# A change to a kernel

A Trainium2 kernel in Tile. Each change is traced through the code before it is run; then its result is given, and at the end why.

## The inputs

From the reference program:

~~~python
D_MODEL = 1024
BATCH = 1
SEQ = 2048
DEPTH = 2
GRID_W = 64
CTX_LEN = 256
N_MIXERS = 2
RMS_EPS = 1e-6
RW_HEAD = 64
RW_WIDTH = D_MODEL
RW_HEADS = RW_WIDTH // RW_HEAD
W_LORA = 64
A_LORA = 64
RW_IN_COLS = 4 * RW_WIDTH + 2 * (W_LORA + A_LORA)
RW_MIX_COLS = 3 * RW_WIDTH + 2 * (W_LORA + A_LORA)
GN_EPS = 64e-5
DA_HEADS = 8
DA_HEAD = 64
DA_VHEAD = 2 * DA_HEAD
DA_QW = DA_HEADS * 2 * DA_HEAD
DA_VW = DA_HEADS * DA_VHEAD
DA_GW = DA_VW
DA_IN_COLS = 2 * DA_QW + DA_VW + DA_GW
SUBLN_EPS = 1e-5
ROPE_THETA = 10000.0
ROPE_FREQS = DA_HEAD // 4
Q_BLOCK = 128
N_A = (DEPTH + 1) // 2
N_B = DEPTH // 2
kernel_name = "hybrid_rwkv7_diffattn_prefix_flow_block"
_drawn_inputs = setup_inputs
def setup_inputs(seed: int = 0) -> dict:
    key = jax.random.key(seed)
    ks = jax.random.split(key, 26)
    f32 = jnp.float32
    nrm = lambda k, shape, s: jax.random.normal(k, shape, f32) * s
    D = D_MODEL
    return {
        "x": nrm(ks[0], (BATCH, SEQ, D), 1.0),
        "c": nrm(ks[1], (BATCH, D), 1.0),
        "ctx": nrm(ks[2], (BATCH, CTX_LEN, D), 1.0),
        "c_ctx": nrm(ks[3], (D,), 1.0),
        "ada_w": nrm(ks[4], (DEPTH, D, 3 * D), 0.5 * D ** -0.5),
        "ada_b": nrm(ks[5], (DEPTH, 3 * D), 0.02),
        "norm_g": 1.0 + nrm(ks[6], (DEPTH, D), 0.02),
        "rw_in": nrm(ks[7], (N_A, D, RW_IN_COLS), D ** -0.5),
        "rw_mu": jax.random.uniform(ks[8], (N_A, RW_MIX_COLS), f32),
        "rw_w0": jax.random.uniform(ks[9], (N_A, 2, RW_WIDTH), f32, minval=-6.0, maxval=-1.0),
        "rw_w2": nrm(ks[10], (N_A, 2, W_LORA, RW_WIDTH), 0.1 * W_LORA ** -0.5),
        "rw_a0": nrm(ks[11], (N_A, 2, RW_WIDTH), 0.1),
        "rw_a2": nrm(ks[12], (N_A, 2, A_LORA, RW_WIDTH), 0.1 * A_LORA ** -0.5),
        "rw_kk": 0.85 + nrm(ks[13], (N_A, RW_WIDTH), 0.05),
        "rw_ka": 1.0 + nrm(ks[14], (N_A, RW_WIDTH), 0.05),
        "rw_rk": nrm(ks[15], (N_A, RW_HEADS, RW_HEAD), 0.1),
        "rw_gn_g": 1.0 + nrm(ks[16], (N_A, RW_WIDTH), 0.02),
        "rw_gn_b": nrm(ks[17], (N_A, RW_WIDTH), 0.02),
        "rw_out": nrm(ks[18], (N_A, RW_WIDTH, D), RW_WIDTH ** -0.5),
        "da_in": nrm(ks[19], (N_B, D, DA_IN_COLS), D ** -0.5),
        "da_qn": 1.0 + nrm(ks[20], (N_B, DA_HEAD), 0.02),
        "da_kn": 1.0 + nrm(ks[21], (N_B, DA_HEAD), 0.02),
        "da_lam": nrm(ks[22], (N_B, 4, DA_HEAD), 0.1),
        "da_subln": 1.0 + nrm(ks[23], (N_B, DA_VHEAD), 0.02),
        "da_out": nrm(ks[24], (N_B, DA_VW, D), DA_VW ** -0.5),
    }
def setup_inputs(seed=0):
    import zlib
    import numpy as np
    out = dict(_drawn_inputs(seed))
    spreads = {}
    factors = {'norm_g': 6.375,
     'rw_w2': 63.92,
     'rw_a0': 7.344,
     'rw_a2': 7.547,
     'rw_gn_g': 64.0,
     'rw_gn_b': 64.0,
     'da_qn': 56.609,
     'da_kn': 64.0,
     'da_lam': 8.0,
     'da_subln': 64.0,
     'rw_kk': 8.0}
    for name, (base, spread) in spreads.items():
        noise = np.random.default_rng([zlib.crc32(name.encode()), seed]).standard_normal(out[name].shape)
        drawn = base * np.exp(spread * noise) if base else spread * noise
        out[name] = jnp.asarray(drawn.astype(out[name].dtype))
    for name, factor in factors.items():
        out[name] = (out[name] * factor).astype(out[name].dtype)
    return out
~~~

## The kernel

This version passes the check below. Parts that the changes do not touch are left out, as marked.

~~~python
import itertools
import math
from contextlib import ExitStack, contextmanager
import numpy as np
import concourse.bass as bass
import concourse.tile as tile
from concourse import mybir
from concourse.masks import make_identity
F32 = mybir.dt.float32
F32R = mybir.dt.float32r
I32 = mybir.dt.int32
AF = mybir.ActivationFunctionType
ALU = mybir.AluOpType
AX = mybir.AxisListType
PSUM = bass.MemoryType.PSUM
DRAM = bass.MemoryType.DRAM
D = 1024
NCTX = 256
NLAT = 2048
T = NCTX + NLAT
KT = 8
# ... lines 22 to 27 left out
def bcast(ap, dim, n):
    ap = ap.unsqueeze(dim)
    shape = list(ap.shape)
    shape[dim] = n
    return ap.broadcast_to(shape)
# ... lines 33 to 35 left out
def in_order(k, *engines):
# ... lines 37 to 39 left out
    last = {}
    for ins in k.nc.cur_bb.bb.instructions[start:]:
        if ins.engine in engines:
            if ins.engine in last:
                k.tc.add_manual_dep(
                    ins, last[ins.engine].name,
                    mybir.DependencyInfo(mybir.DependencyClass.NoSync, mybir.DependencyReason.DATA),
                    reason="issue order")
# ... lines 48 to 71 left out
    k.nc.vector.tensor_tensor(dst_l, ps, dst_h.bitcast(F32), op=ALU.subtract)
# ... lines 73 to 76 left out
def setup(k, st):
    nc, tc, I = k.nc, k.tc, k.I
# ... lines 79 to 83 left out
    with tc.tile_pool(name="p0", bufs=1) as p0, tc.tile_pool(name="p0w", bufs=3) as p0w, \
            tc.tile_pool(name="p0ps", bufs=2, space=PSUM) as pps:
        vecs = []
        for tag, lst in (("va", VEC_A), ("vb", VEC_B)):
            rows = p0.tile([128, 128], F32, name=f"rows_{tag}")
# ... lines 89 to 98 left out
            ps = pps.tile([128, 512], F32, name="ps")
# ... lines 100 to 115 left out
def modulation(k, layer, lo, hi, width, weights, acc, row, bank):
# ... lines 117 to 139 left out
    ps = bank()
# ... lines 141 to 146 left out
    cs = slice(4 * lo, 4 * hi)
# ... lines 148 to 163 left out
    for half in range(2):
# ... lines 165 to 168 left out
    ps = psum()
# ... lines 170 to 180 left out
GROUPS = (
# ... lines 182 to 189 left out
def phase1(k):
    nc, tc, I, S = k.nc, k.tc, k.I, k.S
    vec = k.vec
    with ExitStack() as st:
        pool = lambda name, bufs, **kw: st.enter_context(tc.tile_pool(name=name, bufs=bufs, **kw))
        xp = pool("p1x", 2)
# ... lines 196 to 234 left out
        bank = lambda pool, name: lambda: pool.tile([128, 512], F32, name=name)
# ... lines 236 to 249 left out
        with tc.tile_pool(name="p1a", bufs=3) as wa, tc.tile_pool(name="p1f", bufs=7) as xf:
            first = [prepare(i, xf, 4) for i in range(7)]
            acc = [uqb()]
            for j, _ in enumerate(modulation(k, 0, 0, 4, 4, lambda: wa.tile([128, 2048], F32, name="ada"), acc,
# ... lines 254 to 264 left out
        tiles = {i: prepare(i, xp, 0) for i in range(7, T // 128)}
        up = pool("p1u", 2)
        sp = pool("p1s", 1)
        def load_group(g):
            ew, loads, zeros, segs = GROUPS[g]
            for kt in range(KT):
                raw = (xp.tile([128, D], F32, name="x") if kt % 2 == 0 else
                       xp.tile([128, KT, 128], F32, name="ht").rearrange("p a b -> p (a b)"))
# ... lines 273 to 280 left out
        def weights():
            for col in columns:
# ... lines 283 to 287 left out
                ready.append((col, wH, wL))
                return
        def project(col):
            at, wH, wL = ready.pop()
            assert at == col
            weights()
            acc = [mmb() for _ in blocks]
            for kt in range(KT):
                for wt, ht, last in ((wH, hH, False), (wH, hL, False), (wL, hH, True)):
                    for a, (b0, b1) in zip(acc, blocks):
                        nc.tensor.matmul(a[:, :b1 - b0], wt[:, kt, :], ht[:, kt, b0:b1],
                                         start=(kt == 0 and wt is wH and ht is hH), stop=(kt == KT - 1 and last))
            return acc
        def shifted(acc, mi, name, bufs=None):
            U = up.tile([128, 772], F32, name="U")
            for a, (b0, b1) in zip(acc, blocks):
                nc.scalar.copy(U[:, b0:b1], a[:, :b1 - b0])
            m = up.tile([128, 768], F32, name=name, bufs=bufs)
            at = 0
            for c0, _, n in segs:
                sl = slice(at, at + n)
                nc.gpsimd.tensor_tensor(m[:, sl], U[:, c0 - 1:c0 - 1 + n], U[:, c0 + 1:c0 + 1 + n], op=ALU.add)
                nc.scalar.activation(U[:, c0:c0 + n], U[:, c0:c0 + n], AF.Copy, scale=omu[:, mi:mi + 1])
                nc.vector.scalar_tensor_tensor(m[:, sl], m[:, sl], hmu[:, mi:mi + 1], U[:, c0:c0 + n],
                                               op0=ALU.mult, op1=ALU.add)
                at += n
            return m
        def streams(d, g, p, pc, thw, tha, kk, km, rm, uks):
            nc.gpsimd.tensor_scalar(thw, thw, -HALF_DECAY, -HALF_DECAY, op0=ALU.mult, op1=ALU.add)
            cum, mk = (thw, smask[:, :768]) if d == 0 else (thw[:, ::-1], smask[:, 768:0:-1])
            nc.vector.tensor_tensor_scan(cum, mk, cum, 0.0, ALU.mult, ALU.add)
# ... lines 319 to 323 left out
            E2 = up.tile([128, 12, 64], F32, name="E2", bufs=1)
            nc.scalar.activation(E2, c3, AF.Exp, scale=-1.0)
            nc.vector.tensor_copy(k.dec[:, d, 12 * g:12 * g + 12, p], E1[:, :, 64] if d == 0 else E1[:, :, 0])
            QR = up.tile([128, 12, 2, 64], F32, name="QR")
            BK = up.tile([128, 12, 2, 64], F32, name="BK")
            nc.vector.tensor_tensor(QR[:, :, 0, :], v3(kk), excl, op=ALU.mult)
            nc.vector.tensor_tensor(QR[:, :, 1, :], v3(rm), incl, op=ALU.mult)
# ... lines 331 to 333 left out
            uks.append(uk)
            nc.vector.tensor_tensor(BK[:, :, 1 - d, :], v3(uk), E2, op=ALU.mult)
            nc.vector.scalar_tensor_tensor(E2, v3(tha), 1.0, E2, op0=ALU.add, op1=ALU.mult)
            nc.vector.scalar_tensor_tensor(BK[:, :, d, :], E2, 0.5, v3(kk), op0=ALU.mult, op1=ALU.mult)
            for t, nm in ((QR, "qr"), (BK, "bk")):
                yield lambda queue, t=t, nm=nm: queue.dma_start(
                    out=S[nm][d, 12 * g:12 * g + 12, :, p].rearrange("n c s t -> c n (s t)"),
                    in_=t.rearrange("c n s t -> c n (s t)"))
        w2s = []
        def lora_weights(p):
            cs = slice(p * 128, (p + 1) * 128)
            w2 = wp.tile([128, 4, 128], F32, name="w2r", bufs=1)
            for j, (nm, d) in enumerate((("rw_w2", 0), ("rw_w2", 1), ("rw_a2", 0), ("rw_a2", 1))):
                for half in range(2):
                    nc.sync.dma_start(out=w2[half * 64:half * 64 + 64, j, :], in_=I[nm][0, d, :, cs])
            w2H = wp.tile([128, 4, 128], F32R, name="w2H", bufs=1)
            w2L = wp.tile([128, 4, 128], F32R, name="w2L", bufs=1)
            split_evac(k, w2H, w2L, w2)
            w2s.append((w2H, w2L))
        gates, vtok = [None, None], None
        def bonus(p, pc, uks, rm, vm, gs, segs, out):
            nc.vector.tensor_tensor(uks[0], uks[0], uks[1], op=ALU.add)
# ... lines 356 to 366 left out
            for c0, t0, n in segs:
                sl = slice(at, at + n)
                nc.vector.scalar_tensor_tensor(bv[:, sl], bv[:, sl], hgb[:, pc], sg[:, c0:c0 + n],
                                               op0=ALU.add, op1=ALU.mult)
                nc.scalar.activation(sg[:, c0:c0 + n], sg[:, c0:c0 + n], AF.Copy, scale=hgg[:, pc])
                out.dma_start(out=S["sgg"][:, p, t0:t0 + n], in_=sg[:, c0:c0 + n])
                at += n
            out.dma_start(out=S["bv"][:, p, gs], in_=bv)
        pending = iter(())
        for g in range(len(GROUPS)):
            ew, _, _, segs = GROUPS[g]
# ... lines 378 to 386 left out
            for j, nm in enumerate(("w", "a")):
                acc = project(4 * D + 128 * j)
                if j == 1:
                    for _ in pending:
# ... lines 391 to 394 left out
                for d in range(2):
                    s = sp.tile([128, 768], F32R, name=f"st_{nm}{d}")
                    me, other = (slice(0, 64), slice(64, 128)) if d == 0 else (slice(64, 128), slice(0, 64))
                    nc.scalar.copy(s[me], m[me])
                    nc.vector.tensor_tensor(s[other], m[me], s[me].bitcast(F32), op=ALU.subtract)
                    lora[(nm, d)] = s
            def lora_out(d, j, w2H, w2L, p):
                nm, bias = (("w", hw0), ("a", ha0))[j]
                dst = up.tile([128, 768], F32, name=f"th{nm}", bufs=2)
                for b in range(2):
                    ps = uqb()
                    bs = slice(384 * b, 384 * b + 384)
                    for h, wt in enumerate((w2H, w2L)):
# ... lines 408 to 412 left out
            for p in range(NPAIR):
                pc = slice(p, p + 1)
                w2H, w2L = w2s.pop()
                acc = project(D + p * 128)
                km = shifted(acc, 8 + p, "km")
                sq = up.tile([128, 768], F32, name="kt", bufs=1)
                nc.scalar.activation(sq, km, AF.Square, scale=kkv[:, pc])
                thw = [lora_out(0, 0, w2H, w2L, p)]
                if p < len(nxt):
                    next(tiles[nxt[p]])
                acc = project(p * 128)
                for _ in pending:
# ... lines 425 to 428 left out
                for j in range(6):
                    nc.tensor.matmul(ps[:, 2 * j:2 * j + 2], sq[:, j * 128:(j + 1) * 128], bd2,
                                     start=(j == 0), stop=True, skip_group_check=True)
                ss = up.tile([128, 12], F32, name="ss")
                nc.vector.tensor_scalar(ss, ps[:, :12], 1e-12, None, op0=ALU.add)
                rsb = up.tile([128, 12, 64], F32, name="kt", bufs=1)
                rsqrt(k, up, ss, 12, "kk", out=rsb, spread=64)
                acc = project(2 * D + p * 128)
                vm = shifted(acc, 16 + p, "vm")
                thw.append(lora_out(1, 0, w2H, w2L, p))
                kk = up.tile([128, 768], F32, name="kk", bufs=1)
# ... lines 440 to 453 left out
                def by_token(vtok):
                    if p % 2 == 0:
                        vtok = up.tile([128, 6, 2, 2, 64], F32, name="vtok", bufs=1)
                    for b in range(2):
# ... lines 458 to 461 left out
                        nc.scalar.copy(vtok[:, 3 * b:3 * b + 3, :, p % 2, :],
                                       ps[:, :384].rearrange("p (j a v) -> p j a v", a=2, v=64))
                    if p % 2 == 1:
                        for a in range(2):
                            c0 = a * 512 + (p - 1) * 64
                            nc.sync.dma_start(out=S["v"][gs, c0:c0 + 128].rearrange("(j p) c -> p j c", p=128),
                                          in_=vtok[:, :, a].rearrange("p j q v -> p j (q v)"))
                    return vtok
                def second():
                    tha.append(lora_out(1, 1, w2H, w2L, p))
                    if p + 1 < NPAIR:
                        lora_weights(p + 1)
                    stores = list(streams(1, g, p, pc, thw[1], tha[1], kk, km, rm, uks))
                    late = stores[1:] if end else []
                    for store in stores[:len(stores) - len(late)]:
                        store(nc.sync)
                    return late
                if end:
                    by_token(vtok)
                    late = second()
                    pending = bonus(p, pc, uks, rm, vm, gs, segs, out)
                    next(pending)
                    next(pending)
                gacc = project(3 * D + p * 128)
                sg = up.tile([128, 772], F32, name="sg", bufs=1)
                for a, (b0, b1) in zip(gacc, blocks):
                    nc.scalar.activation(sg[:, b0:b1], a[:, :b1 - b0], AF.Tanh, scale=0.5)
                    nc.vector.scalar_tensor_tensor(sg[:, b0:b1], sg[:, b0:b1], 1.0, a[:, :b1 - b0],
                                                   op0=ALU.add, op1=ALU.mult)
                gates[p % 2] = sg
                if not end:
                    vtok = by_token(vtok)
                if p < len(nxt):
                    next(tiles[nxt[p]])
                if not end:
                    second()
                    pending = bonus(p, pc, uks, rm, vm, gs, segs, out)
                    next(pending)
        for _ in pending:
            pass
        for store in late:
            store(nc.scalar)
ORDER = (list(range(NCH)), list(range(NCTX // CH - 1, -1, -1)) + list(range(NCH - 1, NCTX // CH - 1, -1)))
def causal_masks(k, pool):
    nc = k.nc
    mk = pool.tile([128, 2, 64], F32, name="causalK")
    mp = pool.tile([128, 1, 64], F32, name="causalP")
    nc.vector.memset(mk, 1.0)
    nc.vector.memset(mp, 1.0)
    for half in range(2):
        for v, d, strict in ((mk[:, 0], 1 - half, True), (mk[:, 1], 1 - half, False), (mp[:, 0], half, False)):
            v = v[half * 64:half * 64 + 64]
            step = 1 if d == 0 else -1
            nc.gpsimd.affine_select(out=v, in_=v, pattern=[[step, 64]], base=-1 if strict else 0,
                                    channel_multiplier=-step, compare_op=ALU.is_ge, fill=0.0)
    return mk, mp
LEAD = 5
def phase2(k):
    nc, tc, S = k.nc, k.tc, k.S
    ident = k.ident
    LO, HI = slice(0, 64), slice(64, 128)
    half = (LO, HI)
    other = (HI, LO)
    with ExitStack() as st:
        pool = lambda name, bufs, **kw: st.enter_context(tc.tile_pool(name=name, bufs=bufs, **kw))
        cx = pool("p2x", 1)
# ... lines 528 to 544 stand in the diff
        ji = "p i j -> p j i"
        wide = [128, NPAIR, 2, 64]
        nch = getattr(k, "nchunk", NCH)
        def load(pool, name, nm, d, i):
            t = pool.tile(wide, F32, name=name)
# ... lines 550 to 564 stand in the diff
                        rows, p = half[ab], 4 * q + j
                        nc.tensor.matmul(f2(out[ab][(other if key else half)[d], j]), BK[d][rows, p, 1 - d if key else d],
                                         f2(QR[d][rows, p]), start=(j == 0), stop=True, skip_group_check=True)
            return out
        def scores_k(q, BK, QR, KS):
            for ab, ps in enumerate(products(q, BK, QR, True)):
                h0 = 8 * ab + 4 * q
                nc.vector.tensor_tensor(KS[:, h0:h0 + 4], ps, bcast(mk, 1, 4), op=ALU.mult)
        def scores_b(q, BK, QR, A, Pb, par):
            for ab, ps in enumerate(products(q, BK, QR, False)):
                h0 = 8 * ab + 4 * q
                nc.scalar.copy(A[:, 16 * par + h0:16 * par + h0 + 4], ps[:, :, 0])
                nc.vector.tensor_tensor(Pb[:, h0:h0 + 4], ps[:, :, 1], bcast(mp[:, 0], 1, 4), op=ALU.mult)
# ... lines 578 to 597 stand in the diff
            nc.vector.transpose(Tt[lanes(0)].rearrange(ji), N[lanes(0)].rearrange(ji))
            yield
            nc.vector.transpose(Tt[lanes(3)].rearrange(ji), N[lanes(3)])
            yield
            nc.vector.transpose(Dg[LO].rearrange(ji), N[LO])
            yield
# ... lines 604 to 610 stand in the diff
            for h in range(16):
                c = 16 * par + h
                for e, m, uc in parts:
                    nc.tensor.matmul(ps[m, h], A[e, c, uc], Tt[e, c], start=(h == 0), stop=True, skip_group_check=True)
            for e, m, uc in parts:
                nc.scalar.copy(Tt[m, cs], ps[m])
        def join(par):
# ... lines 618 to 625 stand in the diff
                c = 16 * par + h
                for e, m, uc in parts:
                    nc.tensor.matmul(ps[e, h], Tt[m, c], U[m, c, uc], start=(h == 0), stop=True, skip_group_check=True)
            for e, m, uc in parts:
                nc.scalar.copy(U[e, cs, uc], ps[e])
            yield
        def turned(d, BK, KB):
            out = [ch.tile([128, 4, 128], F32, name="chps") for _ in range(2)]
            for q, ps in enumerate(out):
# ... lines 635 to 731 stand in the diff
                more = m < nch
                par = m % 2
                def turn_keys(d):
                    if 0 <= i + 1 < nch:
                        KB[i + 1, d] = bt.tile(wide, F32, name=f"KB{d}")
                        turned(d, BT.pop((i + 1, d)), KB[i + 1, d])
                    if 0 <= i + 2 < nch:
                        BT[i + 2, d] = load(tp, "BT", "bk", d, i + 2)
                def fill():
                    if not more:
                        step(mods[1])
                    elif i < -1:
                        step(mods[0])
                        step(inv0)
                if i == -1:
                    for gen in (mods[0], inv0):
# ... lines 748 to 754 stand in the diff
                    for d in range(2):
                        QR[m + 1, d] = load(qp, "QR", "qr", d, m + 1)
                    BK[m + 1, 0] = load(bp, "BK", "bk", 0, m + 1)
# ... lines 758 to 784 stand in the diff
                    A.pop(group)
# ... lines 786 to 802 stand in the diff
                    BK[m + 1, 1] = load(bp, "BK", "bk", 1, m + 1)
                if even:
# ... lines 805 to 818 stand in the diff
    for k0 in range(0, KT, kts):
        raw = raw_pool.tile([128, kts, n], F32, name="wraw")
        k.nc.sync.dma_start(out=raw, in_=src[k0 * 128:(k0 + kts) * 128].rearrange("(a p) c -> p a c", p=128))
        split_evac(k, dst_h[:, k0:k0 + kts], dst_l[:, k0:k0 + kts], raw)
def matmul_split(k, ps, sH, sL, mH, mL, k0=0, k1=KT):
    for kt in range(k0, k1):
        for s, m, last in ((sH, mH, False), (sH, mL, False), (sL, mH, True)):
            k.nc.tensor.matmul(ps, s(kt), m(kt), start=(kt == 0 and s is sH and m is mH),
                               stop=(kt == KT - 1 and last))
READ = "B A A H M0 M1 A G N B R R M2 R N A M3 B N N"
def readout(k):
    nc, tc, S = k.nc, k.tc, k.S
    with ExitStack() as st:
        pool = lambda name, bufs, **kw: st.enter_context(tc.tile_pool(name=name, bufs=bufs, **kw))
        small = pool("p3z", 2)
        op = pool("p3o", 2)
        sp = pool("p3s", 2)
        xp = pool("p3x", 3)
        yp = pool("p3y", 2)
        gp = pool("p3g", 2)
        wps = [pool(f"p3w{half}", 1) for half in range(2)]
        hp = pool("p3h", 2)
        mm = pool("p3mm", 4, space=PSUM)
        tp = pool("p3t", 4, space=PSUM)
        mmb = lambda: mm.tile([128, 512], F32, name="mmps")
        tpb = lambda: tp.tile([128, 512], F32, name="tps")
        flat = lambda t: t.rearrange("p a b -> p (a b)")
        ab = lambda t: t.rearrange("p (a b) v -> p a b v", a=2)
        gates = k.gates
        wH, wL = ([wps[half].tile([128, KT, 512], F32R, name=name) for half in range(2)] for name in ("woH", "woL"))
        def rows(i, first):
            ts = slice(128 * i, 128 * i + 128)
            of = op.tile([128, 16, 64], F32, name="of")
            ob = op.tile([128, 16, 64], F32, name="ob")
            sgg = gp.tile([128, NPAIR, 128], F32, name="sgg")
            bv = gp.tile([128, NPAIR, 128], F32, name="bv")
            nc.sync.dma_start(out=flat(of), in_=S["o"][0, ts])
            nc.sync.dma_start(out=flat(ob), in_=S["o"][1, ts])
            (nc.vector if first else nc.gpsimd).tensor_tensor(of, of, ob, op=ALU.add)
            nc.sync.dma_start(out=sgg, in_=S["sgg"][:, :, ts])
            nc.sync.dma_start(out=bv, in_=S["bv"][:, :, ts])
            yield
            mean = small.tile([128, 16], F32, name="mean")
            nc.vector.tensor_reduce(mean, of, axis=AX.X, op=ALU.add)
            nc.vector.tensor_scalar(mean, mean, 1.0 / 64, None, op0=ALU.mult)
            nc.vector.tensor_tensor(of, of, bcast(mean, 2, 64), op=ALU.subtract)
            nc.scalar.activation(ob, of, AF.Square)
            yield
            var = stat.s[:, :16]
            nc.vector.tensor_reduce(var, ob, axis=AX.X, op=ALU.add)
            nc.vector.tensor_scalar(var, var, 1.0 / 64, 64e-5, op0=ALU.mult, op1=ALU.add)
            yield
            rstd = stat.y[:, :16]
            yn = flat(ob).rearrange("p (b c) -> p b c", c=128)
            nc.vector.tensor_tensor(yn.rearrange("p b (a v) -> p a b v", a=2), ab(of), ab(bcast(rstd, 2, 64)),
                                    op=ALU.mult)
            yield
            for half in range(2):
                hs = slice(4 * half, 4 * half + 4)
                ps = tpb()
                for j in range(4):
                    nc.tensor.transpose(ps[:, 128 * j:128 * j + 128], yn[:, 4 * half + j], k.ident)
                nc.vector.tensor_tensor(sgg[:, hs], ps.rearrange("p (a b) -> p a b", b=128), sgg[:, hs], op=ALU.mult)
                yield
            (nc.vector if first else nc.gpsimd).tensor_tensor(sgg, sgg, bv, op=ALU.add)
# ... lines 884 to 887 left out
        def product(i, yH, yL):
            which = 1 if 128 * i < NCTX else 0
            x = xp.tile([128, D], F32, name="x")
            nc.sync.dma_start(out=x, in_=src_rows(k, 128 * i, 128))
            def products():
                for half in range(2):
                    ps = mmb()
                    for k0 in range(0, KT, 4):
                        matmul_split(k, ps, lambda kt: yH[:, kt], lambda kt: yL[:, kt], lambda kt: wH[half][:, kt],
                                     lambda kt: wL[half][:, kt], k0, k0 + 4)
                        yield ps
            def sums(half, ps):
                cs = slice(512 * half, 512 * half + 512)
                t = sp.tile([128, 512], F32, name="gated")
                nc.vector.tensor_tensor(t, ps, gates[which][:, cs], op=ALU.mult)
                nc.gpsimd.tensor_tensor(x[:, cs], x[:, cs], t, op=ALU.add)
                if half == 1 and which == 0:
                    nc.sync.dma_start(out=S["x1"][128 * i - NCTX:128 * i - NCTX + 128], in_=x)
            def norms():
# ... lines 907 to 909 left out
                nc.vector.tensor_scalar(ss, ss, 1.0 / D, 1e-6, op0=ALU.mult, op1=ALU.add)
# ... lines 911 to 913 left out
                for half in range(2):
                    flip_half(k, 1, which, tpb, x, h, 0, half)
                    yield
                nc.sync.dma_start(out=S["ht"][:, :, 128 * i:128 * i + 128], in_=h)
            return products(), sums, norms()
        N = T // 128
        order = (1, 0, *range(2, N))
        todo = [rows(i, j == 0) for j, i in enumerate(order)]
        raws = {}
        def fetch(q):
            if q % 2 == 0:
                raws[q] = [k.raw.tile([128, 4, 256], F32, name="wraw") for _ in range(2)]
            else:
                raws[q] = [flat(k.raw.tile([128, KT, 128], F32, name="hraw")).rearrange("p (a c) -> p a c", c=256)
                           for _ in range(2)]
            for j, raw in enumerate(raws[q]):
                nc.sync.dma_start(out=raw, in_=k.I["rw_out"][0][512 * j:512 * j + 512, 256 * q:256 * q + 256]
                                  .rearrange("(a p) c -> p a c", p=128))
        def split(q):
            for j, raw in enumerate(raws.pop(q)):
                at = slice(4 * j, 4 * j + 4)
                cs = slice(256 * (q % 2), 256 * (q % 2) + 256)
                split_evac(k, wH[q // 2][:, at, cs], wL[q // 2][:, at, cs], raw)
        engines = (mybir.EngineType.PE, mybir.EngineType.DVE, mybir.EngineType.Activation, mybir.EngineType.Pool)
        step = lambda g: next(g, None)
# ... lines 939 to 942 left out
        def ahead(gen):
            stat.s = small.tile([128, 17], F32, name="stat")
            for _ in range(3):
                step(gen)
            for _ in roots(0, 16):
                pass
            step(gen)
        with in_order(k, *engines):
# ... lines 951 to 959 left out
            for _ in range(3):
                y = step(todo[0])
# ... lines 962 to 964 left out
        norms, last = none, None
        with in_order(k, *engines):
            for j in range(N + 1):
                nxt = todo[j + 1] if j + 1 < N else none
                after = todo[j + 2] if j + 2 < N else none
                stat.s = small.tile([128, 17], F32, name="stat")
                root = roots(0 if j + 2 < N else 16, 17 if j else 16)
                if j < N:
                    products, sums, following = product(order[j], *y)
# ... lines 974 to 976 left out
                for what in READ.split():
                    kind = what[0]
                    if kind == "A":
                        step(after)
                    elif kind == "B" and j + 1 < N:
                        y = step(nxt)
                    elif kind == "M":
                        ps[int(what[1]) // 2] = step(products)
                    elif kind == "G" and j < N:
                        sums(0, ps[0])
                    elif kind == "H" and last:
                        last()
                    elif kind == "N":
                        step(norms)
                    elif kind == "R":
                        step(root)
                step(norms)
                norms, last = following, lambda sums=sums, ps=ps: sums(1, ps[1])
                if N > j >= N - 4 and j % 2 == 0:
                    in_weights(k, k.early, k.ahead, (j - N + 4) // 2)
                if N > j >= N - 3 and j % 2 == 1:
                    k.rows.append(in_rows(k, NCTX + 128 * len(k.rows)))
def in_weights(k, pool, ready, n):
    if n % 2 == 0:
        ready.append([pool.tile([128, KT, 512], F32R, name=name) for name in ("wH", "wL")])
    wH, wL = (t[:, :, 256 * (n % 2):256 * (n % 2) + 256] for t in ready[-1])
    cs = slice(256 * (n % 16), 256 * (n % 16) + 256)
    split_weights(k, k.raw, wH, wL, k.I["da_in"][0][:, cs])
def in_rows(k, t0):
    raw = k.raw.tile([128, KT, 128], F32, name="hraw")
    k.nc.sync.dma_start(out=raw, in_=k.S["ht"][:, :, t0:t0 + 128])
# ... lines 1008 to 1010 left out
def rope_tables():
    rows = np.repeat(np.arange(NLAT // 64), 64).astype(np.float32)
    cols = np.tile(np.arange(64), NLAT // 64).astype(np.float32)
    inv = (np.float32(10000.0) ** (-np.arange(16, dtype=np.float32) / np.float32(16))).astype(np.float32)
    ang = np.stack([rows[:, None] * inv, cols[:, None] * inv], axis=1)[:, :, None, :]
# ... lines 1016 to 1018 left out
    out[1, NCTX:] = np.sin(ang) * np.array([1.0, -1.0], np.float32)[:, None]
    return out.reshape(2, T, 64)
def project1(k):
    nc, tc, I, S = k.nc, k.tc, k.I, k.S
    with ExitStack() as st:
        pool = lambda name, bufs, **kw: st.enter_context(tc.tile_pool(name=name, bufs=bufs, **kw))
# ... lines 1025 to 1027 left out
        rp = pool("p4t", 1)
        ep = pool("p4e", 4)
        mm = pool("p4mm", 6, space=PSUM)
        gains = {}
        for j, nm in enumerate(("da_qn", "da_kn")):
# ... lines 1033 to 1042 left out
        ready, count = k.ahead, itertools.count(2 * len(k.ahead))
        def weights():
            n = next(count)
            if n < 16 * T // GRP:
                in_weights(k, wp if n // 2 % 2 else k.early, ready, n)
        def store(c, t0, out):
            kind = "qqkkvvgg"[c]
            r0 = t0 - NCTX if kind in "qg" else t0
            nc.sync.dma_start(out=S[{"q": "q", "k": "k", "v": "v1", "g": "sg1"}[kind]]
                              [r0:r0 + 128, 512 * (c % 2):512 * (c % 2) + 512], in_=out)
        def normed(c, g, tab, pair):
            n = len(pair)
            sqs = []
            ss = ep.tile([128, 2, 8], F32, name="ss", bufs=2)
            for j, (i, ps) in enumerate(pair):
# ... lines 1058 to 1128 left out
QTL = NLAT // 128
# ... lines 1130 to 1133 left out
def attention(k):
    nc, tc, I, S = k.nc, k.tc, k.I, k.S
    with ExitStack() as st:
        pool = lambda name, bufs, **kw: st.enter_context(tc.tile_pool(name=name, bufs=bufs, **kw))
        cp = pool("p5c", 1)
        rp = pool("p5r", 2)
        kp = pool("p5k", 2)
        qp = pool("p5q", 3)
        pp = pool("p5p", 2)
# ... lines 1143 to 1145 left out
        sc = pool("p5sc", 1, space=PSUM)
# ... lines 1147 to 1159 left out
        heads = {}
# ... lines 1161 to 1183 left out
        def keys(h):
# ... lines 1185 to 1212 left out
        tiles = {}
        def scores(n, c, between):
            h, t = divmod(n, QTL)
            qh, ql = queries[n]
            cs = slice(128 * c, 128 * c + 128)
# ... lines 1218 to 1247 left out
        def values(n):
            h, t = divmod(n, QTL)
            H = heads[h]
            P0 = tiles.pop(n)[0]
            acc = pv.tile([128, 128], F32, name="pv")
            at = {}
            def transpose(b, eng):
                b0, b1 = BANKS[b]
                ps = tp.tile([128, 512], F32, name="tps")
                for c in range(b0, b1, 128):
                    nc.tensor.transpose(ps[:, c - b0:c - b0 + 128], P0[:, c:c + 128], k.ident)
                at[b] = ap.tile([128, 512], F32, name="at", bufs=4)
                (eng.copy if eng is nc.scalar else eng.tensor_copy)(at[b][:, :b1 - b0], ps[:, :b1 - b0])
            def product(b):
                b0, b1 = BANKS[b]
                for c in range(b0, b1, 128):
                    nc.tensor.matmul(acc, at[b][:, c - b0:c - b0 + 128], H.v[:, c // 128], start=(c == 0),
                                     stop=(c == T - 128))
            def close():
                nc.vector.tensor_copy(H.o[:, t], acc)
            def square():
                sq = sp.tile([128, 128], F32, name="sq", bufs=1)
                nc.scalar.activation(sq, H.o[:, t], AF.Square, accum_out=H.ss[:, t:t + 1])
            return transpose, product, close, square
        def readout1(h, t0, t1):
# ... lines 1273 to 1285 left out
            for c in range(t0, t1, 4 if t0 == 0 else 2):
                cs = slice(c, c + (4 if t0 == 0 else 2))
                eng = nc.gpsimd
# ... lines 1289 to 1294 left out
        N = nh * QTL
        load_head(0)
        for _ in keys(0):
            pass
        qs = [query(n) for n in range(N)]
        for _ in qs[0]:
            pass
        for _ in qs[1]:
# ... lines 1303 to 1309 left out
        with in_order(k, mybir.EngineType.PE, mybir.EngineType.DVE, mybir.EngineType.Activation, mybir.EngineType.Pool):
            for n in range(N + 2):
# ... lines 1312 to 1318 left out
                joint = combine(n - 1, *zs.pop(n - 1)) if 1 <= n <= N else none
# ... lines 1320 to 1366 left out
def finish(k):
    nc, tc, S = k.nc, k.tc, k.S
    with ExitStack() as st:
# ... lines 1370 to 1373 left out
        xp = pool("p6x", 5)
# ... lines 1375 to 1379 left out
        def rows(i):
# ... lines 1381 to 1395 left out
        def products(group, n, before):
            for half in range(2):
                cs = slice(512 * half, 512 * half + 512)
# ... lines 1399 to 1412 left out
        def weights(q):
            cs = slice(256 * q, 256 * q + 256)
            split_weights(k, wr, wH[:, :, cs], wL[:, :, cs], k.I["da_out"][0][:, cs])
        weights(0)
        first = [(i, rows(i)) for i in range(4)]
# ... lines 1418 to 1422 left out
SCRATCH = {
# ... lines 1424 to 1438 left out
def block(tc, ins, out):
    with ExitStack() as st:
        k = Ctx()
        k.nc, k.tc, k.I, k.out = tc.nc, tc, ins, out
        dram = st.enter_context(tc.tile_pool(name="scratch", bufs=1, space=DRAM))
        k.S = {name: dram.tile(shape, F32, name=f"s_{name}") for name, shape in SCRATCH.items()}
# ... lines 1445 to 1472 left out
~~~

## The check

Each version is built for the chip and then run in the instruction-level simulator with its race detector on. The run must end, and the outputs must be finite and agree with the reference within bounds. A version can fail by a data race, a semaphore race, a deadlock, NaN or inf, wrong values, a read of memory that it has not written, or a refusal by the build. The simulator fills memory that was never written with NaN and refuses most reads of bytes that still belong to an earlier tile. Tile gives a tile its slot at its first write; tiles of one tag take their slots in the order in which the code first writes them, while other ready work may be reordered; a deadlock over slots is found when the kernel is built. The race detector takes semaphore waits and drains, with what follows from them, as order. Queue order serves between TensorE's matmuls and transposes, except in the row-tile case below; on another engine it does not order a compute instruction's write after an earlier compute instruction's read, whatever the distance. It also counts as data races, when nothing orders them, two engines on one PSUM bank and 32-partition quadrant, reads included; two matmuls from different row tiles of one tiling mode into one bank and quadrant; and two Pool instructions in which different Q7 cores both read or both write the same 16 partitions, the cores being counted from each operand's start partition. A wait on an engine's compute instruction covers its earlier compute instructions. Most reads of SBUF or PSUM bytes last written under another tensor's name are refused, padding included.

## Change 1, to the kernel above

~~~diff
--- before.py
+++ after.py
@@ -528,17 +528,18 @@
         ip = pool("p2i", 1)
         qp = pool("p2q", 2 * (LEAD + 1))
         kp = pool("p2k", LEAD)
-        pp = pool("p2p", LEAD)
+        pp = pool("p2p", LEAD + 1)
         bp = pool("p2b", 3)
         tp = pool("p2t", 2)
         bt = pool("p2bt", 1)
         rp = pool("p2r", 2)
-        sc = pool("p2sc", 2, space=PSUM)
-        xo = pool("p2xo", 1, space=PSUM)
-        ch = pool("p2ch", 2, space=PSUM)
+        xp = pool("p2xp", 2, space=PSUM)
+        op = pool("p2op", 1, space=PSUM)
+        ch = pool("p2ch", 4, space=PSUM)
         Tt = cx.tile([128, 32, 32], F32, name="Tt")
         Dg = cx.tile([128, 32, 32], F32, name="Dg")
         U = cx.tile([128, 32, 64], F32, name="U")
+        RU = cx.tile([128, 16, 64], F32, name="RU")
         St = cx.tile([128, 2, NPAIR, 64], F32, name="St")
         seen = cx.tile([128, 1], F32, name="seen")
         f2 = lambda ap: ap.rearrange("p a b -> p (a b)")
@@ -550,15 +551,13 @@
             nc.sync.dma_start(out=t, in_=S[nm][d, ORDER[d][i]])
             return t
         def values(i):
-            RS = []
+            RV = rp.tile([128, 16, 64], F32, name="RV")
             for d in range(2):
-                t = rp.tile([128, 16, 64], F32, name=f"RS{d}")
                 n = ORDER[d][i]
-                nc.sync.dma_start(out=t[other[d]], in_=S["v"][64 * n:64 * n + 64].rearrange("t (h v) -> t h v", v=64))
-                RS.append(t)
-            return RS
+                nc.sync.dma_start(out=RV[other[d]], in_=S["v"][64 * n:64 * n + 64].rearrange("t (h v) -> t h v", v=64))
+            return RV
         def products(q, BK, QR, key):
-            out = [sc.tile([128, 4, 2, 64], F32, name="scps") for _ in range(2)]
+            out = [ch.tile([128, 4, 2, 64], F32, name="chps") for _ in range(2)]
             for j in range(4):
                 for d in range(2):
                     for ab in range(2):
@@ -578,20 +577,23 @@
         lanes = lambda g: slice(32 * g, 32 * g + 32)
         def invert(A, eng):
             N = ip.tile([128, 32, 32], F32, name="N", bufs=2)
+            def eliminate(eng, m0, m1):
+                for m in range(m0, m1):
+                    t = ip.tile([128, 31 - m, m], F32, name="rank1")
+                    eng.tensor_tensor(t, bcast(N[:, m + 1:32, m], 2, m), bcast(N[:, m, 0:m], 1, 31 - m), op=ALU.mult)
+                    eng.tensor_tensor(N[:, m + 1:32, 0:m], N[:, m + 1:32, 0:m], t, op=ALU.subtract)
+                    if eng is nc.vector and m % 5 == 0:
+                        yield N
             for g in range(4):
                 c0 = 32 * (g % 2)
                 out = N[lanes(g)] if g < 2 else N[lanes(g)].rearrange(ji)
                 nc.vector.transpose(out, A[lanes(g), :, c0:c0 + 32].rearrange("p c t -> p t c"))
                 if g < 3:
-                    yield
+                    yield N
+            yield from eliminate(nc.vector, 1, 5)
+            yield from eliminate(eng, 5, 31)
             nc.gpsimd.affine_select(out=N, in_=N, pattern=[[1, 32], [-1, 32]], base=-1, channel_multiplier=0,
                                     compare_op=ALU.is_ge, fill=0.0)
-            for m in range(1, 31):
-                t = ip.tile([128, 31 - m, m], F32, name="rank1")
-                eng.tensor_tensor(t, bcast(N[:, m + 1:32, m], 2, m), bcast(N[:, m, 0:m], 1, 31 - m), op=ALU.mult)
-                eng.tensor_tensor(N[:, m + 1:32, 0:m], N[:, m + 1:32, 0:m], t, op=ALU.subtract)
-                if eng is nc.vector and m % 5 == 0:
-                    yield
             nc.gpsimd.memset(N.rearrange("p i j -> p (i j)")[:, 0:1024:33], -1.0)
             yield N
         def unpack(N):
@@ -604,7 +606,7 @@
             nc.vector.transpose(Dg[HI].rearrange(ji), N[HI].rearrange(ji))
             yield
         parts = ((slice(0, 32), slice(32, 64), slice(32, 64)), (slice(96, 128), slice(64, 96), slice(0, 32)))
-        joint = lambda: (sc if more else ch).tile([128, 16, 32], F32, name="scps" if more else "chps")
+        joint = lambda: ch.tile([128, 16, 32], F32, name="chps")
         def join_rows(A, par):
             cs = slice(16 * par, 16 * par + 16)
             ps = joint()
@@ -618,8 +620,7 @@
             cs = slice(16 * par, 16 * par + 16)
             for g in range(4):
                 r = lanes(g)
-                nc.vector.tensor_scalar(U[r, cs, 32 * (g % 2):32 * (g % 2) + 32], Dg[r, cs], -1.0, None,
-                                        op0=ALU.mult)
+                nc.scalar.mul(U[r, cs, 32 * (g % 2):32 * (g % 2) + 32], Dg[r, cs], -1.0)
             yield
             ps = joint()
             for h in range(16):
@@ -635,97 +636,90 @@
                 for j in range(4):
                     nc.tensor.transpose(ps[:, j], f2(BK[:, 4 * q + j]), ident)
                 nc.scalar.copy(KB[:, 4 * q:4 * q + 4], ps.rearrange("p j (a c) -> p j a c", a=2))
-        def chain(i, QR, KS, Pb, RS, KB):
+        def chain(i, QR, KS, Pb, RV, KB):
             last = i + 1 == NCH
             par = i % 2
-            px = [[xo.tile([128, 8, 64], F32, name=f"x{ab}{d}") for d in range(2)] for ab in range(2)]
-            for p in range(8):
-                for ab in range(2):
+            add = lambda out, lhsT, rhs, start, stop: nc.tensor.matmul(out, lhsT, rhs, start=start, stop=stop,
+                                                                        skip_group_check=True)
+            heads = [(p, ab, 8 * ab + p) for p in range(8) for ab in range(2)]
+            px = [xp.tile([128, 8, 64], F32, name="xps") for _ in range(2)]
+            po = [op.tile([128, 8, 64], F32, name=f"ops{ab}") for ab in range(2)]
+            for p, ab, h in heads:
+                for slot, (t, rows) in enumerate(((px, half), (po, other))):
                     for d in range(2):
-                        h = 8 * ab + p
-                        nc.tensor.matmul(px[ab][d][:, p], f2(KS[other[d], h]), RS[d][other[d], h], start=(p == 0),
-                                         stop=False, skip_group_check=True)
-            nc.vector.tensor_copy(seen, px[1][1][:, 7, 0:1])
+                        add(t[ab][rows[d], p], KS[other[d], h, slot], RV[other[d], h], p == 0, False)
+            nc.vector.tensor_copy(seen, po[1][:, 7, 0:1])
             before = nc.cur_bb.bb.instructions[-1]
             yield
-            QR = both(QR, i)
-            for d in range(2):
+            for slot, (t, rows) in enumerate(((px, half), (po, other))):
                 for p in range(8):
+                    for d in range(2):
+                        for ab in range(2):
+                            add(t[ab][rows[d], p], QR[i, d][half[ab], p, slot], St[half[ab], d, p], False, slot == 0)
+                            if before:
+                                k.tc.add_manual_dep(
+                                    nc.cur_bb.bb.instructions[-1], before.name,
+                                    mybir.DependencyInfo(mybir.DependencyClass.Sync, mybir.DependencyReason.DATA),
+                                    reason="other rows of the array have added to the same banks")
+                                before = None
+                if slot == 0:
                     for ab in range(2):
-                        nc.tensor.matmul(px[ab][d][:, p], f2(QR[d][half[ab], p]), St[half[ab], d, p], start=False,
-                                         stop=False, skip_group_check=True)
-                        if (d, p, ab) == (0, 0, 0):
-                            k.tc.add_manual_dep(
-                                nc.cur_bb.bb.instructions[-1], before.name,
-                                mybir.DependencyInfo(mybir.DependencyClass.Sync, mybir.DependencyReason.DATA),
-                                reason="other rows of the array have added to the same banks")
-                for ab in range(2):
-                    nc.scalar.copy(RS[d][half[d], 8 * ab:8 * ab + 8], px[ab][d][LO])
-            yield
+                        nc.scalar.copy(RU[:, 8 * ab:8 * ab + 8], px[ab])
+            yield
+            if not last:
+                pS = [xp.tile([128, 8, 64], F32, name="xps") for _ in range(2)]
+                for p, ab, h in heads:
+                    for d in range(2):
+                        add(pS[d][half[ab], p], KB[i, d][other[d], p, ab], RV[other[d], h], p == 0, False)
             pa = [ch.tile([128, 8, 64], F32, name="chps") for _ in range(2)]
             for ab in range(2):
                 for p in range(8):
                     for d in range(2):
                         h = 8 * ab + p
-                        nc.tensor.matmul(pa[ab][half[d], p], U[half[d], 16 * par + h], RS[d][half[d], h], start=(p == 0),
-                                         stop=True, skip_group_check=True)
-            for d in range(2):
-                for ab in range(2):
-                    nc.scalar.mul(RS[d][half[d], 8 * ab:8 * ab + 8], pa[ab][half[d]], -1.0)
+                        add(pa[ab][half[d], p], U[half[d], 16 * par + h], RU[half[d], h], p == 0, True)
+                nc.scalar.mul(RU[:, 8 * ab:8 * ab + 8], pa[ab], -1.0)
             yield
             if not last:
-                KB = both(KB, i)
+                for p, ab, h in heads:
+                    for d in range(2):
+                        add(pS[d][half[ab], p], KB[i, d][half[d], p, ab], RU[half[d], h], False, True)
                 for d in range(2):
-                    ps = ch.tile([128, 8, 64], F32, name="chps")
-                    for p in range(8):
-                        for ab in range(2):
-                            nc.tensor.matmul(ps[half[ab], p], KB[d][:, p, ab], RS[d][:, 8 * ab + p], start=(p == 0),
-                                             stop=True, skip_group_check=True)
-                    nc.vector.tensor_tensor(St[:, d], ps, St[:, d], op=ALU.add)
+                    nc.vector.tensor_tensor(St[:, d], pS[d], St[:, d], op=ALU.add)
                     nc.vector.tensor_tensor(St[:, d], St[:, d], bcast(k.dec[:, d, ORDER[d][i]], 2, 64), op=ALU.mult)
-            yield
             for ab in range(2):
                 for p in range(8):
                     for d in range(2):
                         h = 8 * ab + p
-                        nc.tensor.matmul(px[ab][d][HI, p], Pb[half[d], h], RS[d][half[d], h], start=False, stop=True,
-                                         skip_group_check=True)
-                for d in range(2):
-                    nc.scalar.copy(RS[d][other[d], 8 * ab:8 * ab + 8], px[ab][d][HI])
+                        add(po[ab][other[d], p], Pb[half[d], h], RU[half[d], h], False, True)
+                nc.scalar.copy(RV[:, 8 * ab:8 * ab + 8], po[ab])
             for d in range(2):
                 n = ORDER[d][i]
                 (nc.sync if i + 2 < NCH else nc.scalar).dma_start(
-                    out=S["o"][d, 64 * n:64 * n + 64].rearrange("t (h v) -> t h v", v=64), in_=RS[d][other[d]])
+                    out=S["o"][d, 64 * n:64 * n + 64].rearrange("t (h v) -> t h v", v=64), in_=RV[other[d]])
             yield
         step = lambda g: next(g, None)
         none = iter(())
         mk, mp = causal_masks(k, cx)
-        QR, KS, Pb, BK, BT, RS, KB, A = {}, {}, {}, {}, {}, {}, {}, {}
+        QR, KS, Pb, BK, BT, RV, KB, A = {}, {}, {}, {}, {}, {}, {}, {}
         for d in range(2):
             BK[0, d], QR[0, d] = load(bp, "BK", "bk", d, 0), load(qp, "QR", "qr", d, 0)
         nc.gpsimd.memset(St, 0.0)
         nc.gpsimd.memset(U[32:64, :, 0:32], 0.0)
         nc.gpsimd.memset(U[64:96, :, 32:64], 0.0)
         both = lambda t, i: [t[i, d] for d in range(2)]
-        turn = itertools.cycle((("RS0", rp), ("RS1", rp)))
         def spare():
-            name, pool = next(turn)
-            return pool.tile([128, D], F32, name=name)
+            return rp.tile([128, D], F32, name="RV")
         def free():
             return bp.tile([128, D], F32, name="BK")
-        banks = itertools.cycle(f"x{ab}{d}" for ab in range(2) for d in range(2))
         def modulations(parts, space, pool, name):
-            bank = lambda: pool.tile([128, 512], F32, name=name())
+            bank = lambda: pool.tile([128, 512], F32, name=name)
             for layer, lo, hi in parts:
                 yield from modulation(k, layer, lo, hi, 2, space, {lo // 4: bank()}, lambda: space()[0:2, :512], bank)
         mods = [none, none]
         if k.mod:
-            mods = [modulations(((0, 4, 6), (1, 4, 6)), spare, xo, lambda: next(banks)),
-                    modulations(((1, 0, 4),), free, sc, lambda: "scps")]
+            mods = [modulations(((0, 4, 6), (1, 4, 6)), spare, xp, "xps"),
+                    modulations(((1, 0, 4),), free, op, "ops0")]
         inv0, unp, joins, N, chains = none, none, [none, none], {}, {}
-        def first(A):
-            for N[0] in invert(A, nc.vector):
-                yield
         with in_order(k, mybir.EngineType.PE, mybir.EngineType.DVE, mybir.EngineType.Activation, mybir.EngineType.Pool):
             for m in range(nch + LEAD):
                 i, g = m - LEAD, m // 2
@@ -748,7 +742,7 @@
                         for _ in gen:
                             pass
                 if 0 <= i + 1 < nch:
-                    RS[i + 1] = values(i + 1)
+                    RV[i + 1] = values(i + 1)
                 c = chains.pop(i, none)
                 step(c)
                 if m + 1 < nch:
@@ -758,27 +752,38 @@
                 group = (i + 1) // 2
                 even = i >= -1 and i % 2 == 1 and i + 1 < nch
                 odd = i >= 0 and i % 2 == 0
+                if more:
+                    KS[m] = kp.tile([128, 16, 2, 64], F32, name="KS")
+                    Pb[m] = pp.tile([128, 16, 64], F32, name="Pb")
+                    if par == 0:
+                        A[g] = ip.tile([128, 32, 64], F32, name="A", bufs=2)
+                    args = both(BK, m), both(QR, m)
+                    keys = [lambda q=q: scores_k(q, *args, KS[m]) for q in range(2)]
+                    rest = [lambda q=q: scores_b(q, *args, A[g], Pb[m], par) for q in range(2)]
+                    order = rest + keys if par else keys + rest
+                else:
+                    order = [lambda: None] * 4
                 if even:
                     unp = unpack(N.pop(group))
                     joins = [join(0), join(1)]
                 if odd:
                     step(joins[0])
-                if more:
-                    KS[m] = kp.tile([128, 16, 2, 64], F32, name="KS")
-                    scores_k(0, both(BK, m), both(QR, m), KS[m])
+                order[0]()
                 fill()
                 if even:
                     step(unp)
                 step(c)
-                if more:
-                    scores_k(1, both(BK, m), both(QR, m), KS[m])
+                order[1]()
                 fill()
+                if more and par == 1:
+                    inv = invert(A[g], nc.gpsimd if g else nc.vector)
+                    N[g] = step(inv)
                 if even:
                     step(unp)
                 step(c)
                 fill()
-                step(c)
-                fill()
+                if more and par == 1:
+                    step(inv)
                 if even:
                     for w in range(2):
                         join_rows(A[group], w)
@@ -786,17 +791,15 @@
                 if odd:
                     step(joins[1])
                     step(joins[1])
-                if more:
-                    if par == 0:
-                        A[g] = ip.tile([128, 32, 64], F32, name="A", bufs=2)
-                    Pb[m] = pp.tile([128, 16, 64], F32, name="Pb")
-                    scores_b(0, both(BK, m), both(QR, m), A[g], Pb[m], par)
+                order[2]()
                 if even:
                     step(unp)
+                if more and par == 1:
+                    step(inv)
                 turn_keys(0)
                 fill()
+                order[3]()
                 if more:
-                    scores_b(1, both(BK, m), both(QR, m), A[g], Pb[m], par)
                     for d in range(2):
                         del BK[m, d]
                 if m + 1 < nch:
@@ -805,14 +808,14 @@
                     step(unp)
                     step(joins[0])
                 if 0 <= i + 1 < nch:
-                    chains[i + 1] = chain(i + 1, QR, KS.pop(i + 1), Pb.pop(i + 1), RS.pop(i + 1), KB)
+                    chains[i + 1] = chain(i + 1, QR, KS.pop(i + 1), Pb.pop(i + 1), RV.pop(i + 1), KB)
                     step(chains[i + 1])
                 turn_keys(1)
                 if more and par == 1:
                     if g == 0:
-                        inv0 = first(A[0])
+                        inv0 = inv
                     else:
-                        for N[g] in invert(A[g], nc.gpsimd):
+                        for _ in inv:
                             pass
 def split_weights(k, raw_pool, dst_h, dst_l, src, kts=4):
     n = src.shape[1]
~~~

### Trace

1. The hunks in order.
 - Pools: `pp` goes from LEAD to LEAD+1 buffers. PSUM pools `sc` 2, `xo` 1 and `ch` 2 become `xp` 2, `op` 1 and `ch` 4. New SBUF tile `RU` [128,16,64].
 - `values`: one `RV` tile replaces RS0 and RS1, with each direction's v in its own partition half. `products` draws from `ch`/"chps".
 - `invert`: elimination moves into `eliminate`, and the first four trips are on Vector. The affine_select moves after it.
 - `joint` always uses `ch`. The negation in `join` moves to Scalar.
 - `chain`: px (tag xps), po (tags ops0 and ops1), pS (xps) and pa (chps). Key and state products are reordered.
 - Modulation: scratch tiles take tag "RV". The accumulators take "xps" for mods[0] and "ops0" for mods[1].
 - Loop: scores go through `order`, one step(c)/fill pair is gone, and `inv` is stepped in pieces.

2. PSUM total. Before, sc had 2 banks, xo 4 tags × 1 and ch 2, giving 8. After, xps has 2, ops0 and ops1 1 each, and chps 4, giving 8. A [128,8,64] F32 tile is 2 KiB per partition, exactly one bank. The total fits.

3. SBUF growth. `RU` adds 4 KiB and one `Pb` slot adds 4 KiB. Dropping the second RS tag at 2 buffers frees 8 KiB. The net is 0 within these pools.

4. Row tiles into px and po. KS products use rows other[d] and write px[ab][half[d]] and po[ab][other[d]]. QR products use rows half[ab] in the same banks, so an ordering wait is needed. `nc.vector.tensor_copy(seen, po[1][:, 7, 0:1])` reads what the last KS matmuls wrote (p=7, ab=1, slot 1), over both halves. The first QR matmul has a Sync dependency on it. A wait on PE's late instruction covers its earlier ones, so all KS matmuls are done. `before = None` limits the edge to the first, and PE issues the rest after it. Closed.

5. Pb products into po. They use rows half[d] and write po[ab][other[d]], last written by QR slot 1 from rows half[ab]. Does anything wait in between? Each Pb matmul reads RU, written by `nc.scalar.mul(RU..., pa[ab], -1.0)`. That reads pa, whose matmuls come after the QR slot 1 ones on PE. The wait therefore covers them.

6. pS. The first group writes pS[d][half[ab]] from rows other[d] and the second from rows half[d]. The second reads RU after the pa multiply, and pa is issued after the first group. Within the first group, each bank d sees only one row tile. Start flags: p==0 starts each (d, ab) quadrant pair once, before p=1..7 there. The px slots are free by then because `nc.scalar.copy(RU..., px[ab])` is their last read. Sound.

7. Values. RV[other[d]] holds v and RU[half[d]] holds u. The old full-row `KB[d][:, p, ab]` product is the sum of the two row-half products, and pS has both. The final `nc.scalar.copy(RV[:, ...], po[ab])` puts output rows other[d] where the DMA reads them. The arithmetic agrees.

8. invert. Trip m reads N[:, m+1:32, m] and N[:, m, 0:m] and writes N[:, m+1:32, 0:m], all strictly lower. Zeroing the upper triangle afterwards instead of before changes nothing. The g=3 transpose is followed by `eliminate` without a yield, so all four lanes are written before it reads. For g=0, `inv0 = inv` carries on, drained at i == -1 before unpack. No fault.

9. mods[0] on xps. It is stepped for i < -1 and drained at i == -1 (m=4). The first chain is built at the end of m=4. So at most two of its tiles use the 2 slots, and no px is alive. The scratch tag "RV" is likewise free of `values` until the drain, since `RV[i + 1] = values(i + 1)` follows it.

10. mods[1] on ops0. `fill()` does `if not more: step(mods[1])`, so it runs for m = nch..nch+4, where i = nch-5..nch-1. Chains still run in all five. Does chain use ops0 there? `po = [op.tile(..., name=f"ops{ab}") ...]` makes ops0 the tag of po[0], and `op` has bufs=1, one slot. Before the change this generator used `sc`, which no chain touched, and `joint` moved to `ch` in the tail precisely to leave it alone.

11. Trip m = nch by hand. At the end of m-1, chain i's first step wrote po[0], which takes the ops0 slot. At the top of m, step(c) adds the QR products and copies px, and po[0] stays live. fill() 1 steps mods[1], whose bank() is an ops0 tile. Then step(c) does pS and pa, and fill() 2 steps mods[1] again. Only the third step(c) writes Pb into po and ends with `nc.scalar.copy(RV[:, ...], po[ab])`, the last read of po[0].

12. If mods[1]'s first accumulating matmul falls in fill 1 or 2, it needs the slot of po[0]. That slot is released only after the Scalar copy, which needs the Pb matmuls. The loop stands inside `in_order(k, PE, DVE, Activation, Pool)`, which ties each PE instruction behind the previous one in code order. The Pb matmuls are therefore behind the modulation matmul: a cycle.

13. Could that matmul come only in fill 3 or 4, after po[0] is released? Then the accumulator holds ops0. `chains[i + 1] = chain(...)` and its step at the end of the trip must write the next po[0]. That needs the accumulator's last read, after its remaining matmuls. Those are issued in later fills, behind the new po matmuls on PE. That too is a cycle, unless the whole accumulation ends inside one trip's window.

14. Is the accumulation that short? The body of `modulation` is left out. Its part here is (1, 0, 4) with width 2. `cs = slice(4 * lo, 4 * hi)` and the [128,2048] tile for width 4 suggest units of 512 columns. So two 1024-column loads for each of 8 K-tiles gives about 16 loads, each into a `free()` tile [128, D]. `free` has 3 slots, and the accumulator is made once, `{lo // 4: bank()}`. The generator is stepped in pieces across the tail, so its accumulator spans several trips. Steps 12 and 13 then apply whichever fill writes first.

15. Does `k.mod` hold? Its setting is left out, but layer 1's modulation is consumed by the readout and comes from here when it is set. Had it been false, both mods would be `none`.

16. Remaining places. `pp` at LEAD+1 covers Pb now made at the head of the trip, while up to five older ones are alive. `KS` was already made before the chain step that frees it. `ch` with 4 slots serves products, turned, joint and pa, each evacuated at once. The Scalar negation in `join` is SBUF to SBUF, legal. None of these fails first.

17. Weighing. Row-tile order, start flags, values and space close. The one standing fault is the single ops0 slot shared by the tail's chain output bank and the long-lived modulation accumulator under forced PE order. Such a cycle over slots is found at build, before any run. Only an unseen `modulation` that does its whole accumulation in one short window, or a false `k.mod`, would avoid it. The forecast is a deadlock.

Verdict before the run: it deadlocks (chance of passing: 12 in 100).

### Result

The version deadlocked.

~~~text
DeadlockException: Deadlock detected!
Tile BK_28759 (needed by I-28760, InstDMACopy from kernel.py::126) is waiting for a slot of tag 'BK' (without tag= or offset=, a tile's tag is its name) of pool 'p2b' (bufs=3); all of that tag's slots are held by BK_28517, BK_28592, BK_28669.
Tile RV_28852 (needed by I-28853, InstDMACopy from kernel.py::557) is waiting for a slot of tag 'RV' (without tag= or offset=, a tile's tag is its name) of pool 'p2r' (bufs=2); all of that tag's slots are held by RV_27880, RV_28447.
Tile BT_28757 (needed by I-28758, InstDMACopy from kernel.py::551) is waiting for a slot of tag 'BT' (without tag= or offset=, a tile's tag is its name) of pool 'p2t' (bufs=2); all of that tag's slots are held by BT_28248, BT_28352.
Tile ops0_28516 (needed by I-28519, InstMatmult from kernel.py::129) is waiting for a slot of tag 'ops0' (without tag= or offset=, a tile's tag is its name) of pool 'p2op' (bufs=1); all of that tag's slots are held by ops0_28272.
If the tiles on a line above must be live at the same time, raise bufs= for their tag or give some of them another tag.
  line 1472, in kernel: with tile.TileContext(nc) as tc:
~~~

## Trying a fix

Steps 10 to 12 found this. The message's ops0_28516, wanted by I-28519 (kernel.py::129), is the accumulator of `mods[1]`; ops0_28272, which holds the only slot of tag `ops0` in `p2op`, is the chain's `po[0]`. The BK, RV and BT lines queue behind that cycle.

~~~diff
--- before.py
+++ after.py
@@ -719,5 +719,5 @@
         if k.mod:
             mods = [modulations(((0, 4, 6), (1, 4, 6)), spare, xp, "xps"),
-                    modulations(((1, 0, 4),), free, op, "ops0")]
+                    modulations(((1, 0, 4),), free, ch, "chps")]
         inv0, unp, joins, N, chains = none, none, [none, none], {}, {}
         with in_order(k, mybir.EngineType.PE, mybir.EngineType.DVE, mybir.EngineType.Activation, mybir.EngineType.Pool):
@@ -818,4 +818,6 @@
                         for _ in inv:
                             pass
+            for _ in mods[1]:
+                pass
 def split_weights(k, raw_pool, dst_h, dst_l, src, kts=4):
     n = src.shape[1]
~~~

With no `products` in the tail, the accumulator and the modulation's later bank leave two of four `chps` slots for `turned`, `joint` and `pa`, which evacuate within their own step. PSUM stays at 8 banks. The change cut the tail from 25 fills to 20, so the added drain guards against an unfinished `mods[1]`; it is empty otherwise. The risk is a fault that the build stop hid, in the reordered chain or the left-out `modulation`. Chance of passing: 80 in 100.

The patched version passed the check.

The run confirms that the patched version builds and agrees with the reference; it was not run on a chip. Moving `mods[1]` to `chps` cures the fault for the check and adds no forced order. In the tail it gives up slots that `turned`, `joint` and `pa` had to themselves. That two stay free rests on the left-out body of `modulation`. The added drain was not tested alone, so its need is unproven.

## Why change 1 failed

A slot is freed only by its tile's last access, and `in_order` fixes the order on PE: where the tag has one slot, the holder's last use must not stand behind the newcomer's first write. The message and the code give this rule.

On a chip. The build stops while the instructions are being ordered, so no program exists and nothing reaches a chip.

The trace in hindsight. The forecast was right, for the right cause. Steps 10 to 12 hold and decided it.

Steps 14 and 15 rested on left-out lines: the length of the accumulation and the setting of `k.mod`. The result settles `k.mod` as set, since the modulation's tile on `ops0` was asked for. Of the cases in steps 12 and 13, the message likely fits step 12, because a modulation matmul is the one waiting.

Step 9 counted at most two tiles for `mods[0]`, but steps 10 to 13 did not ask whether `mods[1]` needs two, the accumulator and `ps = bank()`, with one `ops0` slot. No run tested that. In the patched version `chps` has four slots.

To carry over. When a change moves a background generator's PSUM tiles onto another pool's tag, list every tile of that tag live at the generator's steps. Where they can outnumber the tag's `bufs` and the engine order is forced, check that a holder's last use does not depend on anything that the order puts behind the newcomer's first write.
